# A change to a kernel

A Trainium2 kernel in raw Bass. Each change is traced through the code before it is run; then its result is given, and at the end why.

## The inputs

From the reference program:

~~~python
D_MODEL = 1024
BATCH = 1
SEQ = 512
DEPTH = 2
DEC_BATCH = 1
DEC_SEQ = 32
PAST_LEN = 256
CHUNK = 64
Q_BLOCK = 128
EPS = 1e-6
H_A = 8
A_NOPE = 64
A_ROPE = 32
A_V = 64
Q_LORA = 384
KV_LORA = 256
ROPE_THETA = 10000.0
H_B = 8
D_B = 64
H_C = 8
D_C = 64
H_IDX = 8
D_IDX = 64
TOPK_MAX = 256
NUM_BUCKETS = 32
MAX_DISTANCE = 256
N_BRANCH = 3
MIX_W = 512
D_FF = 2816
IN_SPLITS = (Q_LORA, KV_LORA, A_ROPE,
             H_B * D_B, H_B * D_B, H_B * D_B,
             H_C * D_C, D_C, D_C, H_IDX * D_IDX, D_IDX, H_IDX,
             D_MODEL, D_MODEL, D_MODEL)
IN_OFFSETS = tuple(int(o) for o in np.cumsum(IN_SPLITS)[:-1])
N_IN = int(sum(IN_SPLITS))
kernel_name = 'hybrid_mla_stickbreak_dsa_stream'
_drawn_inputs = setup_inputs
def setup_inputs(seed: int = 0) -> dict:
    key = jax.random.key(seed)
    ks = jax.random.split(key, 24)
    def nrm(k, shape, scale):
        return jax.random.normal(k, shape, jnp.float32) * scale
    def gain(k, shape):
        return 1.0 + 0.02 * jax.random.normal(k, shape, jnp.float32)
    return {
        'x_prompt': nrm(ks[0], (BATCH, SEQ, D_MODEL), 1.0),
        'x_sample': nrm(ks[1], (DEC_BATCH, DEC_SEQ, D_MODEL), 1.0),
        'cache_mla_ckv': nrm(ks[2], (DEPTH, DEC_BATCH, PAST_LEN, KV_LORA), 1.0),
        'cache_mla_krope': nrm(ks[3], (DEPTH, DEC_BATCH, PAST_LEN, A_ROPE), 1.0),
        'cache_sb_k': nrm(ks[4], (DEPTH, DEC_BATCH, PAST_LEN, H_B, D_B), 1.0),
        'cache_sb_v': nrm(ks[5], (DEPTH, DEC_BATCH, PAST_LEN, H_B, D_B), 1.0),
        'cache_dsa_k': nrm(ks[6], (DEPTH, DEC_BATCH, PAST_LEN, D_C), 1.0),
        'cache_dsa_v': nrm(ks[7], (DEPTH, DEC_BATCH, PAST_LEN, D_C), 1.0),
        'cache_dsa_kidx': nrm(ks[8], (DEPTH, DEC_BATCH, PAST_LEN, D_IDX), 1.0),
        'rel_bias': nrm(ks[9], (NUM_BUCKETS, H_C), 0.3),
        'ffn_pre_gain': gain(ks[10], (DEPTH, 2, D_MODEL)),
        'w_ffn_up': nrm(ks[11], (DEPTH, 2, D_MODEL, 2 * D_FF), D_MODEL ** -0.5),
        'w_ffn_down': nrm(ks[12], (DEPTH, 2, D_FF, D_MODEL), D_FF ** -0.5),
        'ffn_post_gain': gain(ks[13], (DEPTH, 2, D_MODEL)),
        'mix_pre_gain': gain(ks[14], (DEPTH, D_MODEL)),
        'w_in': nrm(ks[15], (DEPTH, D_MODEL, N_IN), D_MODEL ** -0.5),
        'mla_q_norm': gain(ks[16], (DEPTH, Q_LORA)),
        'w_mla_uq': nrm(ks[17], (DEPTH, Q_LORA, H_A * (A_NOPE + A_ROPE)), Q_LORA ** -0.5),
        'mla_kv_norm': gain(ks[18], (DEPTH, KV_LORA)),
        'w_mla_ukv': nrm(ks[19], (DEPTH, KV_LORA, H_A * (A_NOPE + A_V)), KV_LORA ** -0.5),
        'w_branch': nrm(ks[20], (DEPTH, N_BRANCH, MIX_W, D_MODEL), MIX_W ** -0.5),
        'w_o': nrm(ks[21], (DEPTH, D_MODEL, D_MODEL), D_MODEL ** -0.5),
        'mix_post_gain': gain(ks[22], (DEPTH, D_MODEL)),
    }
def setup_inputs(seed=0):
    import zlib
    import numpy as np
    out = dict(_drawn_inputs(seed))
    spreads = {}
    factors = {'mla_q_norm': 6.367, 'mla_kv_norm': 2.973}
    for name, (base, spread) in spreads.items():
        noise = np.random.default_rng([zlib.crc32(name.encode()), seed]).standard_normal(out[name].shape)
        drawn = base * np.exp(spread * noise) if base else spread * noise
        out[name] = __import__('jax').numpy.asarray(drawn.astype(out[name].dtype))
    for name, factor in factors.items():
        out[name] = (out[name] * factor).astype(out[name].dtype)
    return out
~~~

## The kernel

This version passes the check below. Parts that the changes do not touch are left out, as marked.

~~~python
import math
from contextlib import ExitStack
import numpy as np
import concourse.bass as bass
from concourse import mybir
F32 = mybir.dt.float32
F32R = mybir.dt.float32r
BF16 = mybir.dt.bfloat16
ALU = mybir.AluOpType
ACT = mybir.ActivationFunctionType
AX_X = mybir.AxisListType.X
P = 128
DEPTH, D, D_FF = 2, 1024, 2816
SEQ, NEW, PAST = 512, 32, 256
TOK = SEQ + NEW
HALF = TOK // 2
NKEY = SEQ + PAST + NEW
# ... lines 18 to 20 left out
H, DH, ROPE = 8, 64, 32
Q_LORA, KV_LORA = 384, 256
MIX = H * DH
KD, KF = D // P, D_FF // P
KQ, KKV = Q_LORA // P, KV_LORA // P
EPS = 1e-6
TOPK = min(256, SEQ // 4)
TOPK_S = min(256, (PAST + NEW) // 4)
# ... lines 29 to 34 left out
W_S = PAST + NEW
SLOT = 2048
NSLOT = 4
CH_FFN = KF + 2 * KD
CH_MIX = 48
CH_LAYER = 2 * CH_FFN + CH_MIX
assert CH_LAYER % NSLOT == 0
# ... lines 42 to 48 stand in the diff
T_FFN = (2 * KF + KD) // 2
T_MIX = 26
T_LAYER = 2 * T_FFN + T_MIX
T_A, T_M, T_B = 0, T_FFN, T_FFN + T_MIX
NORMS = {"pre_a": (0, 0, 8), "post_a": (1, 8, 8), "mix": (2, 16, 8), "q": (3, 24, 3), "kv": (4, 27, 2),
# ... lines 54 to 59 left out
SPREAD = {n: i for i, n in enumerate(("pre_a", "post_a", "mix", "mix_post", "pre_b", "post_b"))}
# ... lines 61 to 69 left out
N_BP = N_HP * NBLK
# ... lines 71 to 84 left out
FILL = [(n, a, b) for n, spans in enumerate(FILLS) for a, b in spans]
TILES = mixer_tiles()
assert len(TILES) == 2 * T_MIX
TILE = {name: i for i, name in enumerate(TILES)}
V_CHUNKS = 4
LATE_TILES = TILES[8:12] + TILES[14:27]
MIX_CHUNKS = ([("w_in", i, 2048, TILES[2 * i + 1]) for i in range(3)]
              + [("w_vb", i, 1024, f"V{i}" if i + 1 < V_CHUNKS else "v1") for i in range(V_CHUNKS)]
              + [("w_in", 3 + i, 2048 if i < 8 else 1024, LATE_TILES[min(2 * i + 1, 16)]) for i in range(9)]
              + [("w_uq", 0, 1536, "uq3"), ("w_uq", 1, 1536, "qs1"), ("w_ukn", 0, 1024, "kA3"), ("w_ukv", 0, 1024, "vA3")]
              + [("w_mg", 3 * n + b, 1536, m) for m, (b, n) in enumerate(MERGES)]
              + [("w_out", i, 2048, f"wo{2 * i + 1}") for i in range(4)])
assert len(MIX_CHUNKS) == CH_MIX
IN_PIECES = ([(i // 2, (i % 2) * 1024, 1024) for i in range(6)] + [(3 + i, 0, 1024) for i in range(V_CHUNKS)]
# ... lines 99 to 105 stand in the diff
    with ExitStack() as ctx:
        def sb(name, shape, dt=F32):
            return ctx.enter_context(nc.sbuf_tensor(name, shape, dt))
# ... lines 109 to 114 stand in the diff
        uT_r = nc.alloc_sbuf_tensor_at("uT_r", [P, KD, TOK], F32R, offset=uT_at)
        ring_at = nc.sbuf_base
        ring = sb("ring", [P, NSLOT, SLOT])
        ring_r = nc.alloc_sbuf_tensor_at("ring_r", [P, NSLOT, SLOT], F32R, offset=ring_at)
# ... lines 119 to 130 left out
        ARENA = 35400
# ... lines 132 to 134 left out
        def region_r(name, at, *shape):
            return nc.alloc_sbuf_tensor_at(name, [P, *shape], F32R, offset=arena_at + 4 * at)
# ... lines 137 to 151 left out
        piece_m = region_r("piece_m", ARENA - 2048, 2, 1024)
        u_norm_m = region(23448, KD, TOK)
        u_lm = region_r("u_lm", 23448, KD, TOK)
        raw_h = region_r("raw_h", 9 * TOK, KD, TOK)
        raw_l = region_r("raw_l", 17 * TOK, KD, TOK)
# ... lines 157 to 160 left out
        kC = region(4032, NKEY)
        qC = region(4832, 4, TOK)
        qB = region(7008, 4, TOK)
        kB = region(9184, 4, NKEY)
        kr = region(12384, NKEY)
        msk = arena[:, 13536:13536 + 784].bitcast(BF16)
        ckv = region(14320, KKV, NKEY)
# ... lines 168 to 173 stand in the diff
        rel = x_flat[:, 0:1024].rearrange("p (a b) -> p a b", a=2)
        rstd_kv = xT[:, 0, :]
        acc = x_flat
        topw, eqv, cum = (x_flat[:, 2688 + 512 * i:3200 + 512 * i] for i in range(3))
# ... lines 178 to 183 left out
        VA = region(0, 7, 512)
        kA = region(9184, 4, NKEY)
# ... lines 186 to 197 left out
        o_l = [region_r(f"o_l{b}", at, 4, TOK) for b, at in enumerate((21272, 7008, 4832))]
        o_h = [region_r(f"o_h{b}", at, 4, TOK) for b, at in enumerate((11360, 27928, 13536))]
        merged_l = region_r("merged_l", 0, KD, TOK)
        merged_h = region_r("merged_h", 15712, KD, TOK)
# ... lines 202 to 205 left out
        S = {n: sem(n) for n in (
            "consts_in", "gain_in", "table_out", "table_in", "xnew", "hready", "sq_ready", "sq_used",
            "root", "inv", "spread", "rstd_in", "yscaled", "cache_in", "rows_out", "y_out", "idx_done", "idx_rel", "idx_acc",
            "sel_ready", "lat_ready", "rope_step", "qr_ready", "dve_step", "act_step", "sb_done", "sb_soft",
            "sb_sp_ready", "sb_cum", "sb_later", "sb_a_ready", "sb_pv", "sb_out", "s_done", "s_read", "bias_ready", "probs_ready",
# ... lines 211 to 217 stand in the diff
        vacated = [sem("tile_vacated0"), sem("tile_vacated1")]
        x_in = [sem(f"x_in{k}") for k in range(KD)]
        loaded = [sem(f"slot_loaded{i}") for i in range(NSLOT)]
        blk = ctx.enter_context(nc.Block())
# ... lines 222 to 244 left out
        def turn_of(name):
            return T_M + TILE[name] // 2
# ... lines 247 to 265 left out
        def _(sp):
            sp.dma_start(gain[:], d["gains"]).then_inc(S["gain_in"], 16)
            def load(src, n, ch):
                slot = ch % NSLOT
                sp.dma_start(ring[:, slot, 0:n], src).then_inc(loaded[slot], 16)
            def one(name, l, i):
                return d[name][bass.ds(l, 1), bass.ds(i, 1)].rearrange("l c p n -> p (l c n)")
            def consumed(l, u, turn):
                sp.wait_ge(done[u], l * T_LAYER + turn + 1)
# ... lines 275 to 305 left out
            def mixer(l):
                sp.wait_ge(S["xnew"], l * 24 + 16)
                sp.dma_start(d["xs"], xT[:]).then_inc(S["x_saved"], 16)
                for k in range(CH_MIX):
# ... lines 310 to 321 left out
                    if k + NSLOT < CH_MIX:
                        name, i, n, _ = MIX_CHUNKS[k + NSLOT]
# ... lines 324 to 336 left out
            for i in range(NSLOT):
                sp.wait_ge(loaded[i], 16 * (DEPTH * CH_LAYER // NSLOT))
        N_CACHE = 7
        @blk.gpsimd
        def _(pool):
# ... lines 342 to 345 left out
            def low(l, p0, i, ch, at, n, buf=piece_m):
                pool.wait_ge(S["w_high"], l * PC_LAYER + p0 + i + 1)
                hi, w = buf[:, ch[1], 0:n].bitcast(F32), ring[:, ch[0] % NSLOT, at:at + n]
                nc.gpsimd.tensor_tensor(ring_r[:, ch[0] % NSLOT, at:at + n], w, hi, ALU.subtract).then_inc(S["w_low"], 1)
# ... lines 350 to 359 left out
            for l in range(DEPTH):
# ... lines 361 to 364 left out
                def lows(a, b):
                    for i in range(a, b):
                        ch, at, n = IN_PIECES[i]
# ... lines 368 to 385 left out
                def evacuated(name):
                    pool.wait_ge(vacated[TILE[name] % 2], l * T_LAYER + turn_of(name) + 3)
                    alone(pool)
                lows(4, 5)
                pool.wait_ge(done[1], l * T_LAYER + turn_of("qI3") + 1)
# ... lines 391 to 409 left out
                pool.dma_start(d["o_kr"][bass.ds(l, 1)].rearrange("l p b -> p (l b)")[:, 0:SEQ], kr[0:ROPE, 0:SEQ]).then_inc(S["rows_out"], 16)
                pool.dma_start(d["o_kr"][bass.ds(l, 1)].rearrange("l p b -> p (l b)")[:, SEQ:TOK], kr[0:ROPE, KEY_NEW:NKEY]).then_inc(S["rows_out"], 16)
                pool.wait_ge(S["lat_ready"], l * 7 + 7)
                alone(pool)
                row("p_ckv", ckv[:, :, 0:SEQ])
                row("s_ckv", ckv[:, :, KEY_NEW:NKEY])
                evacuated("kB3")
                evacuated("kB2")
                row("p_kb", kB[:, :, 0:SEQ])
                row("s_kb", kB[:, :, KEY_NEW:NKEY])
                def split(b, o, n):
                    for k in range(4):
                        alone(pool)
                        nc.gpsimd.tensor_copy(o_h[b][:, k, :], o[:, k, :]).then_inc(S["split"], 1)
                    for k in range(4):
# ... lines 425 to 435 stand in the diff
                pool.wait_ge(S["table_out"], 16)
                alone(pool)
                for h in range(4):
                    pool.dma_start(T5[:, h, :], toeplitz(h, P, 0, 512)).then_inc(S[t5_sem(h)], 16)
                for h in range(H):
                    j, g = h % 4, h // 4
                    pool.dma_start(T5s[32 * j:32 * j + 32, g, :], toeplitz(h, NEW, 128, W_S)).then_inc(S["t5s_in"], 16)
# ... lines 443 to 447 left out
                split(0, qAn, 8)
# ... lines 449 to 455 left out
                        alone(pool)
                        for h in (h0, h0 + 1):
                            pool.dma_start(T5[:, h % 4, :], toeplitz(h, P, 0, 512)).then_inc(S[t5_sem(h)], 16)
                for m in range(2 * KD, N_MERGE):
# ... lines 460 to 466 stand in the diff
        @blk.tensor
        def _(pe):
            mm = nc.tensor.matmul
            pe.sem_inc(vacated[0], 2)
            pe.sem_inc(vacated[1], 2)
# ... lines 472 to 487 left out
            def chunk(l, ch, i=0):
                pe.wait_ge(loaded[ch % NSLOT], (l * (CH_LAYER // NSLOT) + ch // NSLOT + i + 1) * 16)
                return ring[:, ch % NSLOT, :]
            def open_tile(l, u, turn):
                pe.wait_ge(vacated[u], l * T_LAYER + turn + 2)
            def product(u, steps, n=(0, HALF, TOK), first=True, last=True, m=P):
# ... lines 494 to 498 left out
                if last:
                    ins.then_inc(done[u], 1)
# ... lines 501 to 523 left out
            def sum_half(l, norm, b):
                j, q0, K = NORMS[norm]
                at, m = FIRST_HALF[norm]
                n = l * N_FIRST + at + m
                if b == 0:
                    pe.wait_ge(S["root"], l * N_NORM + j + 1)
                    pe.wait_ge(S["sq_used"], l * N_SQ + q0 + K + 2 - m)
                    if norm == "mix_post":
                        pe.wait_ge(S["half_added"], l + 1)
                else:
                    pe.wait_ge(S["sq_used"], l * N_SQ + q0 + K + 1)
# ... lines 535 to 542 left out
                else:
                    pe.wait_ge(S["sq_ready"], l * N_SQ + q0 + K)
                quarters(sq[:, (K - 1) % 2, :], False).then_inc(S["half_sum" if b == 0 else "sq_used"], 1)
# ... lines 546 to 555 left out
            def square_sum(l, norm, k):
                j, q0, K = NORMS[norm]
# ... lines 558 to 562 left out
                if norm in SPREAD:
                    sum_quarters(sq[:, k % 2, :], k == 0, k == K - 1).then_inc(S["sq_used"], 1)
# ... lines 565 to 569 left out
            def split_product(l, u, piece, hs, w_l, x_h, x_l, first=True, last=True, buf=piece_m, filled=None):
                K = len(x_h)
                pe.wait_ge(S["w_high"], piece + 1)
# ... lines 573 to 578 left out
                pe.wait_ge(S["w_low"], piece + 1)
# ... lines 580 to 583 left out
                ins.then_inc(S["half_read"] if not last else filled or done[u], 1)
            def product_of(g, b, w, x, k, start, stop):
                return mm(PS[:, 2 * g + b, 0:HALF], w[:, k * P:k * P + P], x[k][:, HALF * b:HALF * b + HALF], start=start, stop=stop)
            def opening_by_input(l, piece, high, low, x_h, x_l, norm):
                for k in range(KD + LAG):
                    if k < KD:
                        pe.wait_ge(S["u_high"], k + 1)
                        for g in range(2):
                            if k == 0:
                                pe.wait_ge(S["w_high"], piece + g + 1)
# ... lines 594 to 603 left out
                    if k >= LAG:
                        q = k - LAG
                        for g in range(2):
                            if q == 0:
                                pe.wait_ge(S["w_low"], piece + g + 1)
                            for b in range(2):
                                ins = product_of(g, b, low[g], x_h, q, False, q == KD - 1)
                            if q == KD - 1:
                                ins.then_inc(done[g], 1)
                pe.wait_ge(S["root"], l * N_NORM + NORMS[norm][0] + 2)
                pe.wait_ge(S["w_high"], piece + 3)
# ... lines 615 to 618 left out
                pe.wait_ge(S["w_low"], piece + 3)
# ... lines 620 to 622 left out
                ins.then_inc(done[0], 1)
            def opening(l, post, l2, turn, piece, high, low, x_h, x_l, ready_h, ready_l):
# ... lines 625 to 662 left out
                for g in range(3):
# ... lines 664 to 667 left out
                    ins.then_inc(done[g % 2], 1)
            def first_pair(l, piece, w_l, x_h, x_l, ready, buf, units=(0, 1)):
                for k in range(KD + LAG):
                    if k < KD:
                        pe.wait_ge(S[ready[0]], ready[1] + k + 1)
                        for g in range(2):
                            if k == 0:
                                pe.wait_ge(S["w_high"], piece + g + 1)
# ... lines 676 to 679 left out
                    if k >= LAG:
                        q = k - LAG
                        for g in range(2):
                            if q == 0:
                                pe.wait_ge(S["w_low"], piece + g + 1)
# ... lines 685 to 687 left out
                            if q == KD - 1:
                                ins.then_inc(done[g], 1)
            def ffn(l, t0, c0, p0, pre, post, h0):
# ... lines 691 to 697 left out
                w_l = (ring_r[:, c0 % NSLOT, 0:1024], ring_r[:, c0 % NSLOT, 1024:2048], ring_r[:, (c0 + 1) % NSLOT, 0:1024])
# ... lines 699 to 707 left out
                for g in range(2):
                    pe.wait_ge(vacated[g], l * T_LAYER + t0 + 3)
# ... lines 710 to 718 left out
                pe.wait_ge(vacated[1], l * T_LAYER + t0 + 11 + 2)
                def down(u, turn, n, ch):
                    open_tile(l, u, turn)
                    for kh in range(2):
                        if kh and u == 0:
                            pe.wait_ge(vacated[1], l * T_LAYER + t0 + KF + 2)
# ... lines 725 to 733 left out
                for b in range(2):
                    span = slice(HALF * b, HALF * b + HALF)
                    for kh in range(2):
                        piece = l * PC_LAYER + p0 + 2 * KF + 2 * (KD - 1) + kh
                        w_l = ring_r[:, (c0 + KF + 2 + kh) % NSLOT, :]
                        pe.wait_ge(S["w_high"], piece + 1)
# ... lines 740 to 747 left out
                        pe.wait_ge(S["w_low"], piece + 1)
# ... lines 749 to 751 left out
                        if kh == 1:
                            ins.then_inc(done[1] if b else S["half_done"], 1)
# ... lines 754 to 758 left out
            def mixer(l):
                ch = CH_M
                u_h, u_lo = [uT_r[:, k, :] for k in range(KD)], [u_lm[:, k, :] for k in range(KD)]
                def tile(name, steps, **kw):
                    t = TILE[name]
                    open_tile(l, t % 2, T_M + t // 2)
                    product(t % 2, steps, **kw)
                def split_tile(name, x_h, x_l, chunk_of, at):
                    t, piece = TILE[name], PIECE_OF[name]
# ... lines 768 to 775 left out
                for name in ("qI0", "qI2"):
                    pe.wait_ge(vacated[0], l * T_LAYER + turn_of(name) + 3)
# ... lines 778 to 786 left out
                for i in range(4):
                    piece = 6 + i
                    slot, at, _ = IN_PIECES[piece]
                    w_h, w_l = piece_m[:, piece % 2, :], ring_r[:, (ch + slot) % NSLOT, at:at + 1024]
                    pe.wait_ge(S["w_high"], l * PC_LAYER + PC_M + piece + 1)
# ... lines 792 to 796 left out
                    pe.wait_ge(S["w_low"], l * PC_LAYER + PC_M + piece + 1)
                    for s in range(5):
# ... lines 799 to 801 left out
                        if i == 3 and s == 1:
                            ins.then_inc(done[TILE["v0"] % 2], 1)
                    ins.then_inc(S["v_step"] if i < 3 else done[TILE["v1"] % 2], 1)
                    if i == 0:
                        pe.wait_ge(vacated[TILE["vw"] % 2], l * T_LAYER + turn_of("vw") + 3)
                        pe.wait_ge(S["rstd_mix"], l + 1)
# ... lines 808 to 812 left out
                pe.wait_ge(S["qi_scaled"], l * 5 + 5)
                for p in range(16):
# ... lines 815 to 817 left out
                    for e in range(2):
                        mm(PS[:, 6 + e, 0:w], qI[64 * e:64 * e + 64, h // 2, P * s:P * s + P], kI[64 * e:64 * e + 64, k0:k0 + w],
                           start=True, stop=True).then_inc(S["idx_done"], 1)
                    tile_span(l, f"qC{p // 4}", u_h, u_lo, IN_PIECES[10 + p // 4], 12 * (p % 4), 12 * (p % 4) + 12)
                for i, name in enumerate(("kr", "krs")):
                    tile(name, [(cst[64:96, 6 + i, :], vw_f[64:96, 0:TOK])])
                for name in LATE_TILES[4:]:
                    split_tile(name, u_h, u_lo, *IN_PIECES[PIECE_OF[name]][:2])
                    if name in ("ql1", "ql2", "kv0"):
                        square_sum(l, "q", ("ql1", "ql2", "kv0").index(name))
                    if name in ("qB0", "qB1"):
                        square_sum(l, "kv", ("qB0", "qB1").index(name))
# ... lines 830 to 857 stand in the diff
                alone(pe)
                pe.sem_inc(done[TILE["pad"] % 2], 1)
                pe.sem_inc(vacated[TILE["pad"] % 2], 1)
                pe.wait_ge(S["qr_ready"], l * 2 + 2)
# ... lines 862 to 880 left out
                for b in range(2):
                    for n in (KD - 2, KD - 1):
# ... lines 883 to 885 left out
                        piece = l * PC_LAYER + PC_M + PIECE_OF[f"wo{n}"]
                        w_l = ring_r[:, (ch + OUT_PIECES[n][0]) % NSLOT, OUT_PIECES[n][1]:OUT_PIECES[n][1] + 1024]
                        pe.wait_ge(S["w_high"], piece + 1)
# ... lines 889 to 893 left out
                        pe.wait_ge(S["w_low"], piece + 1)
                        for k in range(KD):
                            ins = product_of(u, b, w_l, m_h, k, False, k == KD - 1)
                        ins.then_inc(done[u] if b else S["half_done"], 1)
                        if b == 1 and u == 0:
                            spread_half(l, "mix_post", 0)
            def tile_span(l, name, x_h, x_l, at, a, e):
                t, piece = TILE[name], l * PC_LAYER + PC_M + PIECE_OF[name]
                u, hs = t % 2, PIECE_OF[name] % 2
                w_l = ring_r[:, (CH_M + at[0]) % NSLOT, at[1]:at[1] + 1024]
                if a == 0:
                    pe.wait_ge(vacated[u], l * T_LAYER + T_M + t // 2 + 2)
                    pe.wait_ge(S["w_high"], piece + 1)
                for j in range(a, e):
                    if j == 4 * KD:
                        pe.wait_ge(S["w_low"], piece + 1)
                    if j < 4 * KD:
                        k = j // 4
                        w, x = piece_m[:, hs, k * P:k * P + P], (x_h, x_l)[j // 2 % 2]
                    else:
                        k = j // 2 - 2 * KD
                        w, x = w_l[:, k * P:k * P + P], x_h
                    ins = mm(PS[:, 2 * u + j % 2, 0:HALF], w, x[k][:, HALF * (j % 2):HALF * (j % 2) + HALF], start=j < 2,
                             stop=j >= 6 * KD - 2)
                    if j == 6 * KD - 1:
# ... lines 919 to 925 stand in the diff
                    j, K = (i, KD) if gate else (i - 48, 4)
                    x_h, x_l = (uT_r, u_lm) if gate else (o_h[b], o_l[b])
                    hs = 0 if gate else 1
                    half = slice(HALF * (j % 2), HALF * (j % 2) + HALF)
                    if j == 0:
                        pe.wait_ge(S["w_high"], piece + hs + 1)
                        if i == 48:
                            if b < 2:
                                pe.wait_ge(S["split"], l * 16 + (16 if b == 0 else 8))
                            else:
                                pe.wait_ge(S["split_c"], l * 2 + 2)
                    if j == 4 * K:
                        pe.wait_ge(S["w_low"], piece + hs + 1)
# ... lines 939 to 947 left out
            def branch_b(l):
                nb, npv = l * N_BU, l * (N_BP + 1)
                rows = (NEW, P, P)
                def scores(u):
# ... lines 952 to 963 left out
                    else:
                        kt = 2 - (u - N_BP)
# ... lines 966 to 1022 left out
            def sample_values(l):
                rows = (NEW, P, P)
                for hp in range(N_HP):
                    for u in (N_BU - 1, N_BU - 2, N_BU - 3):
                        m, kt = rows[u - N_BP], 2 - (u - N_BP)
# ... lines 1028 to 1033 left out
            def attend(l, c):
                V = (VA, VC)[c]
                def scores(q):
# ... lines 1037 to 1042 left out
                    if s < 4:
                        qs = slice(P * s, P * s + P)
# ... lines 1045 to 1134 left out
        def _(act):
# ... lines 1136 to 1144 left out
            def root(l, norm, dst=rstd[:], bank=4):
                j, q0, K = NORMS[norm]
                act.wait_ge(S["sq_used"], l * N_SQ + q0 + K + 2)
                if norm in SPREAD:
                    src = PS[:, 4, 0:QUARTER] if (l, norm) == (0, "pre_a") else PS[:, 6, HALF:HALF + QUARTER]
                    A(root_q, src, ACT.Sqrt, scale=1.0 / (K * P), bias=eps_c[:]).then_inc(S["root"], 1)
# ... lines 1151 to 1153 left out
            def root_half(l, norm, b):
                j, q0, K = NORMS[norm]
                if b == 0:
                    act.wait_ge(S["half_sum"], passage(l, norm) + 1)
                else:
                    act.wait_ge(S["sq_used"], l * N_SQ + q0 + K + 2)
# ... lines 1160 to 1162 left out
            def filled(l, u, turn):
                act.wait_ge(done[u], l * T_LAYER + turn + 1)
            def evac_half(l, norm, y, n, b, turn, scale):
# ... lines 1166 to 1173 left out
                A(y[:, n, span], PS[:, 2 * u + b, 0:HALF], ACT.Copy, scale=scale).then_inc(S["half_copied"] if b == 0 else vacated[u], 1)
            def next_input(l, norm, k, b):
# ... lines 1176 to 1182 left out
                A(dst[:, k, span], xT[:, k, span], ACT.Copy, scale=g_of(l2, NORMS[pre][1] + k)).then_inc(S["half_high" if b == 0 else full], 1)
# ... lines 1184 to 1203 left out
            def high(ch, i, hs, at, n, l, buf=piece_m):
                act.wait_ge(loaded[ch % NSLOT], (l * (CH_LAYER // NSLOT) + ch // NSLOT + i + 1) * 16)
                A(buf[:, hs, 0:n], ring[:, ch % NSLOT, at:at + n], ACT.Copy).then_inc(S["w_high"], 1)
# ... lines 1207 to 1211 left out
            def ffn(l, t0, c0, pre, post, v, following):
# ... lines 1213 to 1216 left out
                if l == 0 and v == 0:
                    act.wait_ge(S["gain_in"], 16)
                    for k in range(KD):
                        act.wait_ge(S["xnew"], k + 1)
                        A(uT_r[:, k, 0:TOK], xT[:, k, :], ACT.Copy, scale=g_of(l, c + k)).then_inc(S["u_high"], 1)
                        square(l, pre, k, xT[:, k, :])
                root(l, pre)
                if l == 0 and v == 0:
                    act.wait_ge(S["tab_ps"], 1)
                    A(topw_tab[0:H, :].rearrange("p (a b) -> p a b", a=2), PS[0:H, 6:8, 0:320], ACT.Copy).then_inc(S["tab_sb"], 1)
# ... lines 1227 to 1231 left out
                A(rstd[:].rearrange("p (a b) -> p a b", a=2), unit(3)[:, :, 0:HALF], ACT.Copy).then_inc(S["rstd_in"], 1)
                def silu(f, j):
                    act.wait_ge(vacated[0], l * T_LAYER + t0 + f + 3)
# ... lines 1235 to 1261 left out
                for n in range(KD):
# ... lines 1263 to 1269 left out
                    if n < KD - 1:
                        act.wait_ge(S["half_read"], q * KD + n + 1)
                        high(c0 + KF + 2 * n + 2, 0, 0, 0, PIECE, l, piece_h)
                    filled(l, u, t0 + KF + n // 2)
                    if n < KD - 1:
                        high(c0 + KF + 2 * n + 3, 0, 1, 0, PIECE, l, piece_h)
                    square(l, post, n, unit(u)[:, :, 0:HALF])
                    A(y_f[:, n, :].rearrange("p (a b) -> p a b", a=2), unit(u)[:, :, 0:HALF], ACT.Copy).then_inc(vacated[u], 1)
            def mixer(l):
                def high_in(i):
# ... lines 1280 to 1287 stand in the diff
                def high_input(k):
                    act.wait_ge(S["u_norm"], l * KD + k + 1)
                    A(uT_r[:, k, :], u_norm_m[:, k, :], ACT.Copy).then_inc(S["u_high"], 1)
                def unit_of(name):
                    return TILE[name] % 2
                def evac(name):
                    t = TILE[name]
                    u = t % 2
                    filled(l, u, T_M + t // 2)
                    if name in PIECE_OF and PIECE_OF[name] > 3:
                        high_in(PIECE_OF[name] + 2)
                    return u
                def to_keys(name, dst, at_hand=False):
                    u = unit_of(name) if at_hand else evac(name)
                    A(dst[:, 0:HALF], PS[:, 2 * u, 0:HALF], ACT.Copy)
                    A(dst[:, HALF:SEQ], PS[:, 2 * u + 1, 0:SEQ - HALF], ACT.Copy)
                    A(dst[:, KEY_NEW:NKEY], PS[:, 2 * u + 1, SEQ - HALF:HALF], ACT.Copy).then_inc(vacated[u], 1)
                def to_queries(name, dst, scale=1.0, at_hand=False):
                    u = unit_of(name) if at_hand else evac(name)
                    A(dst.rearrange("p (a b) -> p a b", a=2), unit(u)[:, :, 0:HALF], ACT.Copy, scale=scale).then_inc(vacated[u], 1)
                def to_blocks(name, dst, u):
                    e = evac(name)
                    A(dst[:, 0:HALF], PS[:, 2 * u, 0:HALF], ACT.Copy)
                    A(dst[:, HALF:SEQ], PS[:, 2 * u + 1, 0:SEQ - HALF], ACT.Copy)
                    A(dst[:, SEQ:SEQ + P].rearrange("p (a b) -> p a b", a=4),
                      PS[:, 2 * u + 1, SEQ - HALF:HALF].unsqueeze(1).broadcast_to([P, 4, NEW]), ACT.Copy).then_inc(vacated[e], 1)
# ... lines 1314 to 1332 left out
                ins.then_inc(vacated[u], 1)
# ... lines 1334 to 1345 left out
                for n in range(2):
# ... lines 1347 to 1350 left out
                    A(VB[:, 2 * n:2 * n + 2, :], unit(u), ACT.Copy).then_inc(vacated[u], 1)
                act.wait_ge(S["x_saved"], 16 * (l + 1))
                i = 0
                for s in range(1, 5):
                    _, w = keys(s)
# ... lines 1356 to 1363 left out
                for i in range(KQ):
                    u = evac(f"ql{i}")
                    square(l, "q", i, unit(u)[:, :, 0:HALF])
                    to_queries(f"ql{i}", ql[:, i, :], at_hand=True)
                for i in range(KKV):
                    u = evac(f"kv{i}")
                    square(l, "kv", i, unit(u)[:, :, 0:HALF])
                    to_keys(f"kv{i}", ckv[:, i, :], at_hand=True)
                root(l, "q")
                for i in range(4):
                    to_queries(f"qB{i}", qB[:, i, :], scale=DH ** -0.5)
                    if i == 2:
                        act.wait_ge(S["idx_acc"], l * 32 + 34)
                        root(l, "kv", rstd_kv, 6)
# ... lines 1378 to 1390 stand in the diff
                for i, kts in enumerate(VA_KEYS):
                    u = evac(f"vA{i}")
# ... lines 1393 to 1400 stand in the diff
                attend(l, 1)
                for m in range(2 * KD, N_MERGE):
                    gate(l, m)
                    branch(l, m)
                act.preload_act_table_set("sqrt_and_others")
                for n in range(KD - 2):
                    u = evac(f"wo{n}")
                    square(l, "mix_post", n, unit(u)[:, :, 0:HALF], scale=0.5)
                    to_queries(f"wo{n}", y_m[:, n, :], scale=0.5, at_hand=True)
                first_high(l, CH_B)
                third_high(l, CH_B)
                pass_on(l, "mix_post", y_m, turn_of("wo7"), 0.5)
            def gate(l, m):
# ... lines 1414 to 1417 left out
                if m + 1 < N_MERGE:
                    high(CH_M + 21 + m, 0, 0, 0, 1024, l)
                else:
                    high(CH_M + OUT_PIECES[0][0], 0, 0, OUT_PIECES[0][1], OUT_PIECES[0][2], l)
            def branch(l, m):
                act.wait_ge(S["br_done"], l * N_MERGE + m + 1)
                if m + 1 < N_MERGE:
# ... lines 1425 to 1431 stand in the diff
                act.preload_act_table_set("natural_log_exp_and_others")
                def extent(u):
                    return (P, P * (u % 4 + 1)) if u < N_BP else (rows[u - N_BP], P)
                def soft(u):
                    m, w = extent(u)
                    e = sb_e[u % 2][0:m, :, 0:w]
                    act.wait_ge(S["sb_done"], nb + u + 1)
                    if u >= 2:
                        act.wait_ge(S["sb_sp_ready"], nb + u - 1)
                    A(e, PS[0:m, pair_bank(u):pair_bank(u) + 2, 0:w], ACT.Abs).then_inc(S["act_step"], 1)
                    act.wait_ge(S["act_step"], st + 2 * u + 1)
                    A(e, e, ACT.Exp, scale=-1.0).then_inc(S["act_step"], 1)
                    act.wait_ge(S["act_step"], st + 2 * u + 2)
                    A(e, e, ACT.Ln, bias=1.0).then_inc(S["sb_soft"], 1)
                def weights(u):
                    m, w = extent(u)
                    act.wait_ge(S["sb_cum"], nb + u + 1)
                    if u >= 4:
                        act.wait_ge(S["sb_pv"], npv + (u - 3 if u < N_BP else N_BP - 2) + 1)
                    A(stick_weights(u)[0:m], PS[0:m, pair_bank(u):pair_bank(u) + 2, 0:w], ACT.Exp).then_inc(S["sb_a_ready"], 1)
                def out_pair(p):
                    act.wait_ge(S["sb_pv"], npv + 4 * p + 5)
                    A(qB[:, p, 0:SEQ], PS[:, 4 + p % 2, :], ACT.Copy).then_inc(S["sb_out"], 1)
                for v in range(N_BU + 2):
                    if v >= 2:
                        weights(v - 2)
                    if v < N_BU:
# ... lines 1459 to 1464 stand in the diff
                    n, b, w = step_of(l, c, q), step_of(l, c, q) % 2, keys(STEPS[q][1])[1]
                    x = probs[n % 3]
                    act.wait_ge(S["bias_ready"], n + 1)
                    if c == 0:
# ... lines 1469 to 1480 left out
                def out_pair(p):
                    g = 5 * (2 * l + c) + p
                    act.wait_ge(S["pv_done"], step_of(l, c, min(4 * p + 3, N_STEP - 1)) + 3)
                    if p < 4:
                        A(dst[:, p, 0:SEQ], PS[:, 4 + g % 2, :], ACT.Copy).then_inc(S["branch_out"], 1)
                    else:
                        A(dst[:, :, SEQ:TOK], PS[:, 4 + g % 2, 0:P].rearrange("p (a b) -> p a b", a=4),
                          ACT.Copy).then_inc(S["branch_out"], 1)
                def dense(i):
                    fill, _, b = FILL[i]
# ... lines 1491 to 1514 left out
        def _(dve):
# ... lines 1516 to 1536 left out
            def pre_norm(l, norm, v, u_f, u_lo):
                rstd_of(l, norm)
                c0 = NORMS[norm][1]
                def rest(k):
                    dve.wait_ge(S["u_high"], (l * 3 + v) * KD + k + 1)
                    V.tensor_tensor(u_lo[:, k, 0:TOK], u_f[:, k, 0:TOK], uT_r[:, k, 0:TOK].bitcast(F32), ALU.subtract).then_inc(S["hready"], 1)
# ... lines 1543 to 1548 left out
            def split_first(k):
                dve.wait_ge(S["u_high"], k + 1)
                V.scalar_tensor_tensor(out=u_l[:, k, :], in0=xT[:, k, :], scalar=g_of(0, NORMS["pre_a"][1] + k),
                                       in1=uT_r[:, k, 0:TOK].bitcast(F32), op0=ALU.mult, op1=ALU.subtract).then_inc(S["hready"], 1)
            def split_next(l, norm, b, k):
# ... lines 1554 to 1559 left out
                else:
                    dve.wait_ge(S["xnew"], 8 + n * KD + k + 1)
                    if pre == "mix":
                        dve.wait_ge(S["raw_high"], l * KD + k + 1)
# ... lines 1564 to 1566 left out
                V.scalar_tensor_tensor(out=lo[:, k, span], in0=xT[:, k, span], scalar=g_of(l2, NORMS[pre][1] + k),
                                       in1=hi[:, k, span].bitcast(F32), op0=ALU.mult, op1=ALU.subtract).then_inc(S["half_low" if b == 0 else full], 1)
            def post_norm(l, norm, y, half):
                n, m = passage(l, norm), FIRST_HALF[norm][1]
                j, c0, _ = NORMS[norm]
# ... lines 1572 to 1617 left out
            def filled(l, u, turn):
                dve.wait_ge(done[u], l * T_LAYER + turn + 1)
# ... lines 1620 to 1647 left out
                V.tensor_copy(halves(rstd[:]), unit(3)[:, :, 0:HALF]).then_inc(S["rstd_mix"], 1)
# ... lines 1649 to 1655 left out
                V.tensor_tensor(x, x, rstd[:, 0:SEQ].unsqueeze(1).broadcast_to([P, 4, SEQ]), ALU.mult).then_inc(S["qi_scaled"], 1)
                for i in range(4):
                    x = qI[:, i, SEQ:SEQ + P].rearrange("p (a b) -> p a b", a=4)
                    V.tensor_tensor(x, x, rstd[:, SEQ:TOK].unsqueeze(1).broadcast_to([P, 4, NEW]), ALU.mult).then_inc(S["qi_scaled"], 1)
# ... lines 1660 to 1770 left out
            def branch_b(l):
                nb = l * N_BU
                rows = (NEW, P, P)
                for at in (0, 896):
                    ins = V.memset(sb_s[:, :, at:at + P], 0.0)
                link(l, ins)
                for u in range(N_BU):
                    m, w = (P, P * (u % 4 + 1)) if u < N_BP else (rows[u - N_BP], P)
                    dve.wait_ge(S["sb_soft"], nb + u + 1)
                    if u >= 3:
                        dve.wait_ge(S["sb_cum"], nb + (u - 2 if u < N_BP else N_BP - 1))
                    V.scalar_tensor_tensor(out=soft_plus(u)[0:m], in0=PS[0:m, pair_bank(u):pair_bank(u) + 2, 0:w], scalar=0.0,
                                           in1=sb_e[u % 2][0:m, :, 0:w], op0=ALU.max, op1=ALU.add).then_inc(S["sb_sp_ready"], 1)
                    if u < N_BP and u % 4 in (1, 2):
                        before = sb_s[:, :, 0:256] if u % 4 == 1 else sb_s[:, :, 896:1280]
                        n = l * 2 * N_HP + 2 * (u // 4) + u % 4
                        dve.wait_ge(S["sb_sp_ready"], nb + u + 1)
                        if u % 4 == 2:
                            dve.wait_ge(S["sb_later"], n - 1)
                        V.tensor_tensor(later_keys(u % 4 + 1), soft_plus(u), before, ALU.add).then_inc(S["sb_later"], 1)
                    if u < N_BP:
                        select_round(l, 3, u)
                dve.wait_ge(S["sb_out"], l * 5 + 5)
# ... lines 1794 to 1878 left out
def kernel(**inputs):
# ... lines 1880 to 1882 left out
    L = DEPTH
    onehot, cst, ropes = shape_constants()
    at = np.concatenate([[0], np.cumsum([384, 256, 32, 512, 512, 512, 512, 64, 64, 512, 64, 8, 1024, 1024, 1024])])
# ... lines 1886 to 1899 left out
    uq = a["w_mla_uq"].reshape(L, KQ, P, H * 96)
# ... lines 1901 to 1964 left out
~~~

## The check

Each version is built for the chip and then run in the instruction-level simulator with its race detector on. The run must end, and the outputs must be finite and agree with the reference within bounds. A version can fail by a data race, a semaphore race, a deadlock, NaN or inf, wrong values, a read of memory that it has not written, or a refusal by the build. The simulator fills memory that was never written with NaN and refuses most reads of bytes that still belong to an earlier tile.

## Change 1, to the kernel above

~~~diff
--- before.py
+++ after.py
@@ -42,7 +42,9 @@
 CH_A, CH_M, CH_B = 0, CH_FFN, CH_FFN + CH_MIX
 PC_FFN = 2 * KF + 2 * KD
 N_IN = 27
-PC_MIX = N_IN + 48 + 8
+N_LAT = 6
+N_G = N_IN + N_LAT
+PC_MIX = N_G + 48 + 8
 PC_A, PC_M, PC_B = 0, PC_FFN, PC_FFN + PC_MIX
 PC_LAYER = 2 * PC_FFN + PC_MIX
 PIECE = 1408
@@ -99,7 +101,9 @@
              + [(7 + i // 2, (i % 2) * 1024, 1024) for i in range(17)])
 assert len(IN_PIECES) == N_IN
 OUT_PIECES = [(44 + i // 2, (i % 2) * 1024, 1024) for i in range(KD)]
-PIECE_OF = {t: i for i, t in enumerate(TILES[:6])} | {t: 10 + i for i, t in enumerate(LATE_TILES)} | {f"wo{n}": N_IN + 48 + n for n in range(KD)}
+PIECE_OF = {t: i for i, t in enumerate(TILES[:6])} | {t: 10 + i for i, t in enumerate(LATE_TILES)} | {f"wo{n}": N_G + 48 + n for n in range(KD)}
+LAT_PIECES = [(16, 0, 768), (16, 768, 768), (17, 0, 768), (17, 768, 768), (18, 0, 1024), (19, 0, 1024)]
+assert len(LAT_PIECES) == N_LAT
 V_DONE = {f"V{i}": i + 1 for i in range(V_CHUNKS - 1)}
 VA_KEYS = [(0, 1), (2, 3), (4, 5), (6,)]
 def build(nc, d):
@@ -109,6 +113,7 @@
         def sem(name):
             return ctx.enter_context(nc.semaphore(name))
         PS = ctx.enter_context(nc.psum_tensor("PS", [P, 8, 512], F32))
+        x_at = (nc.sbuf_base + 31) // 32 * 32
         xT = sb("xT", [P, KD, TOK])
         uT_at = nc.sbuf_base
         uT = sb("uT", [P, KD, TOK])
@@ -168,6 +173,9 @@
         qI = region(15920, 4, SEQ + P)
         ql = region(15920, KQ, TOK)
         rope_t = region(17552, TOK)
+        ql_h, ql_l = region_r("ql_h", 30280, KQ, TOK), region_r("ql_l", 15920, KQ, TOK)
+        ckv_h = [region_r("ckv_h0", 31912, NKEY), nc.alloc_sbuf_tensor_at("ckv_h1", [P, NKEY], F32R, offset=x_at + 4 * TOK)]
+        ckv_l = region_r("ckv_l", 14320, KKV, NKEY)
         kI = region(18480, NKEY)
         wI = region(19280, 5, H)
         x_flat = xT[:].rearrange("p a b -> p (a b)")
@@ -211,7 +219,7 @@
             "pt_done", "pt_copied", "pv_done", "rinv_ready", "norm_ready", "branch_out", "t5_in01", "t5_in2", "t5_in3", "t5s_in",
             "merge_ready", "merge_step", "gate_done", "gate_out", "br_done", "br_out", "x_saved", "x_back", "init_ready", "tab_ps", "tab_sb", "u_norm", "u_high",
             "w_high", "w_low", "half_read", "gate_step", "v_step", "split", "split_c", "vw_turned", "rows_ki", "silu_done", "ropes_in", "masks_ready",
-            "raw_high", "raw_low", "rstd_mix", "qi_scaled",
+            "lat_split", "raw_high", "raw_low", "rstd_mix", "qi_scaled",
             "half_done", "half_copied", "half_sq", "half_added", "half_sum", "half_root", "half_inv", "half_spread", "half_yscaled", "half_xnew",
             "half_high", "half_low", "half_squares")}
         done = [sem("tile_done0"), sem("tile_done1")]
@@ -425,11 +433,35 @@
                         pool.wait_ge(S["split"], l * 16 + n + k + 1)
                         nc.gpsimd.tensor_tensor(o_l[b][:, k, :], o[:, k, :], o_h[b][:, k, :].bitcast(F32), ALU.subtract).then_inc(S["split"], 1)
                 def gate_low(m):
-                    low(l, PC_M, N_IN + 2 * m, (CH_M + 20 + m, 0), 0, 1024)
+                    low(l, PC_M, N_G + 2 * m, (CH_M + 20 + m, 0), 0, 1024)
                 def branch_low(m):
-                    low(l, PC_M, N_IN + 1 + 2 * m, (CH_M + 20 + m, 1), 1024, 512)
+                    low(l, PC_M, N_G + 1 + 2 * m, (CH_M + 20 + m, 1), 1024, 512)
+                def lat_low(i):
+                    ch, at, n = LAT_PIECES[i]
+                    low(l, PC_M, N_IN + i, (CH_M + ch, i % 2), at, n)
+                for k in range(KQ):
+                    nc.gpsimd.tensor_copy(ql_h[:, k, :], ql[:, k, :]).then_inc(S["lat_split"], 1)
+                for k in range(KQ):
+                    pool.wait_ge(S["lat_split"], l * 10 + k + 1)
+                    nc.gpsimd.tensor_tensor(ql_l[:, k, :], ql[:, k, :], ql_h[:, k, :].bitcast(F32), ALU.subtract).then_inc(S["lat_split"], 1)
+                for k in range(KKV):
+                    nc.gpsimd.tensor_copy(ckv_h[k][:], ckv[:, k, :]).then_inc(S["lat_split"], 1)
+                pool.wait_ge(S["rows_out"], 16 * (l * 12 + 12))
+                for k in range(KKV):
+                    pool.wait_ge(S["lat_split"], l * 10 + 6 + k + 1)
+                    nc.gpsimd.tensor_tensor(ckv_l[:, k, :], ckv[:, k, :], ckv_h[k][:].bitcast(F32), ALU.subtract).then_inc(S["lat_split"], 1)
+                lat_low(0)
+                lat_low(1)
                 pool.wait_ge(S["sb_out"], l * 5 + 5)
-                split(1, qB, 0)
+                lat_low(2)
+                for k in range(4):
+                    nc.gpsimd.tensor_copy(o_h[1][:, k, :], qB[:, k, :]).then_inc(S["split"], 1)
+                lat_low(3)
+                for k in range(4):
+                    pool.wait_ge(S["split"], l * 16 + k + 1)
+                    nc.gpsimd.tensor_tensor(o_l[1][:, k, :], qB[:, k, :], o_h[1][:, k, :].bitcast(F32), ALU.subtract).then_inc(S["split"], 1)
+                lat_low(4)
+                lat_low(5)
                 gate_low(0)
                 branch_low(0)
                 pool.wait_ge(S["qr_ready"], l * 2 + 2)
@@ -460,7 +492,7 @@
                     gate_low(m)
                     branch_low(m)
                 for n, (ch, at, m) in enumerate(OUT_PIECES):
-                    low(l, PC_M, N_IN + 48 + n, (CH_M + ch, n % 2), at, m)
+                    low(l, PC_M, N_G + 48 + n, (CH_M + ch, n % 2), at, m)
                 ffn(l, PC_B, CH_B)
             pool.wait_ge(S["rows_out"], 16 * 12 * DEPTH)
             pool.wait_ge(S["rows_ki"], 16 * 2 * DEPTH)
@@ -830,28 +862,46 @@
                 for name in ("v0", "v1", "kB2", "kB3"):
                     pe.wait_ge(vacated[TILE[name] % 2], l * T_LAYER + turn_of(name) + 3)
                 branch_b(l)
-                pe.wait_ge(S["lat_ready"], l * 7 + 3)
+                lat = l * PC_LAYER + PC_M + N_IN
+                def latent_tile(name, piece, at, x_h, x_l, n):
+                    t, K = TILE[name], len(x_h)
+                    u, (slot, w_at, _) = t % 2, LAT_PIECES[piece]
+                    w_l = ring_r[:, (ch + slot) % NSLOT, w_at + at:w_at + at + K * P]
+                    open_tile(l, u, T_M + t // 2)
+                    pe.wait_ge(S["w_high"], lat + piece + 1)
+                    for k in range(K):
+                        for x in (x_h[k], x_l[k]):
+                            for b in range(2):
+                                mm(PS[:, 2 * u + b, 0:n], piece_m[:, piece % 2, at + k * P:at + k * P + P], x[:, n * b:n * b + n],
+                                   start=k == 0 and x is x_h[0], stop=False)
+                    pe.wait_ge(S["w_low"], lat + piece + 1)
+                    for k in range(K):
+                        for b in range(2):
+                            ins = mm(PS[:, 2 * u + b, 0:n], w_l[:, k * P:k * P + P], x_h[k][:, n * b:n * b + n], start=False, stop=k == K - 1)
+                    ins.then_inc(done[u], 1)
+                pe.wait_ge(S["lat_split"], l * 10 + 6)
                 for i in range(8):
-                    w = chunk(l, ch + 16 + i // 4)
-                    at = (i % 4) * KQ * P
-                    tile(TILES[27 + i], [(w[:, at + k * P:at + k * P + P], ql[:, k, :]) for k in range(KQ)])
+                    latent_tile(TILES[27 + i], i // 2, (i % 2) * KQ * P, [ql_h[:, k, :] for k in range(KQ)], [ql_l[:, k, :] for k in range(KQ)], HALF)
                     if i == 0:
                         sample_values(l)
-                pe.wait_ge(S["lat_ready"], l * 7 + 7)
-                w = chunk(l, ch + 18)
+                pe.wait_ge(S["lat_split"], l * 10 + 10)
+                c_l = [ckv_l[:, k, :] for k in range(KKV)]
                 for i in range(4):
-                    tile(f"kA{i}", [(w[:, (i * KKV + k) * P:(i * KKV + k + 1) * P], ckv[:, k, :]) for k in range(KKV)],
-                         n=(0, NKEY // 2, NKEY))
-                w = chunk(l, ch + 19)
+                    latent_tile(f"kA{i}", 4, i * KKV * P, [ckv_h[k][:] for k in range(KKV)], c_l, NKEY // 2)
+                w_l = ring_r[:, (ch + 19) % NSLOT, 0:1024]
+                pe.wait_ge(S["w_high"], lat + 6)
+                pe.wait_ge(S["w_low"], lat + 6)
                 for i, kts in enumerate(VA_KEYS):
                     t = TILE[f"vA{i}"]
                     u = t % 2
                     open_tile(l, u, T_M + t // 2)
                     for b, kt in enumerate(kts):
-                        m = P if kt < 6 else NEW
+                        at = P * kt if kt < 6 else NKEY - P
                         for k in range(KKV):
-                            ins = mm(PS[0:m, 2 * u + b, :], ckv[:, k, P * kt:P * kt + m], w[:, k * 512:k * 512 + 512],
-                                     start=k == 0, stop=k == KKV - 1)
+                            w = slice(512 * k, 512 * k + 512)
+                            mm(PS[:, 2 * u + b, :], ckv_h[k][:, at:at + P], piece_m[:, 1, w], start=k == 0, stop=False)
+                            mm(PS[:, 2 * u + b, :], c_l[k][:, at:at + P], piece_m[:, 1, w], start=False, stop=False)
+                            ins = mm(PS[:, 2 * u + b, :], ckv_h[k][:, at:at + P], w_l[:, w], start=False, stop=k == KKV - 1)
                     ins.then_inc(done[u], 1)
                 for name in ("vA2", "vA3"):
                     pe.wait_ge(vacated[TILE[name] % 2], l * T_LAYER + turn_of(name) + 3)
@@ -919,7 +969,7 @@
                         ins.then_inc(done[u], 1)
             def merge_span(l, m, u, a, e):
                 b = MERGES[m][0]
-                piece = l * PC_LAYER + PC_M + N_IN + 2 * m
+                piece = l * PC_LAYER + PC_M + N_G + 2 * m
                 w_l = ring_r[:, (CH_M + 20 + m) % NSLOT, :]
                 for i in range(a, e):
                     gate = i < 48
@@ -1280,8 +1330,11 @@
                     if i < N_IN:
                         ch, at, n = IN_PIECES[i]
                         high(CH_M + ch, 0, i % 2, at, n, l, piece_f if i in (4, 5) else piece_m)
-                    elif N_IN + 48 <= i < N_IN + 48 + KD:
-                        ch, at, n = OUT_PIECES[i - N_IN - 48]
+                    elif N_IN <= i < N_G:
+                        ch, at, n = LAT_PIECES[i - N_IN]
+                        high(CH_M + ch, 0, (i - N_IN) % 2, at, n, l)
+                    elif N_G + 48 <= i < N_G + 48 + KD:
+                        ch, at, n = OUT_PIECES[i - N_G - 48]
                         high(CH_M + ch, 0, (i - N_IN) % 2, at, n, l)
                 root(l, "mix")
                 high_in(3)
@@ -1378,13 +1431,19 @@
                 for i in range(4):
                     to_keys(f"kB{i}", kB[:, i, :])
                 act.wait_ge(S["rows_ki"], 16 * (l * 2 + 2))
-                branch_b(l)
+                branch_b(l, high_in)
                 act.wait_ge(S["rows_out"], 16 * (l * 12 + 12))
                 for i in range(4):
+                    if i % 2:
+                        filled(l, unit_of(f"uq{i}"), turn_of(f"uq{i}"))
+                        high_in(N_IN + 2 + i // 2)
                     to_queries(f"uq{i}", qAn[:, i, :])
                     if i == 0:
                         act.wait_ge(S["sb_pv"], l * (N_BP + 1) + N_BP + 2)
                         A(qB[:, :, SEQ:TOK], PS[:, 4, 0:P].rearrange("p (a b) -> p a b", a=4), ACT.Copy).then_inc(S["sb_out"], 1)
+                for g in range(2):
+                    filled(l, unit_of(f"qs{g}"), turn_of(f"qs{g}"))
+                    high_in(N_IN + 4 + g)
                 for i in range(4):
                     u = evac(f"kA{i}")
                     A(kA[:, i, :].rearrange("p (a b) -> p a b", a=2), unit(u)[:, :, 0:NKEY // 2], ACT.Copy).then_inc(vacated[u], 1)
@@ -1393,8 +1452,7 @@
                     if len(kts) == 2:
                         A(VA[:, kts[0]:kts[0] + 2, :], unit(u), ACT.Copy).then_inc(vacated[u], 1)
                     else:
-                        m = P if kts[0] < 6 else NEW
-                        A(VA[0:m, kts[0], :], PS[0:m, 2 * u, :], ACT.Copy).then_inc(vacated[u], 1)
+                        A(VA[0:NEW, kts[0], :], PS[P - NEW:P, 2 * u, :], ACT.Copy).then_inc(vacated[u], 1)
                 high(CH_M + 20, 0, 0, 0, 1024, l)
                 high(CH_M + 20, 0, 1, 1024, 512, l)
                 attend(l, 0)
@@ -1425,7 +1483,7 @@
                     high(CH_M + 21 + m, 0, 1, 1024, 512, l)
                 else:
                     high(CH_M + OUT_PIECES[1][0], 0, 1, OUT_PIECES[1][1], OUT_PIECES[1][2], l)
-            def branch_b(l):
+            def branch_b(l, high_in):
                 nb, st, npv = l * N_BU, l * 2 * N_BU, l * (N_BP + 1)
                 rows = (NEW, P, P)
                 alone(act)
@@ -1459,6 +1517,8 @@
                         soft(v)
                     if v >= 7 and v % 4 == 3:
                         out_pair((v - 7) // 4)
+                    if v in (12, 16):
+                        high_in(N_IN + (v - 12) // 4)
             def attend(l, c):
                 dst = (qAn, qC)[c]
                 def softmax(q):
~~~

### Trace

Step 1. The hunks, in order.
- Constants: N_LAT = 6, N_G = 33, PC_MIX = 33+48+8 = 89. PIECE_OF for wo moves to N_G+48+n. LAT_PIECES covers chunks 16 to 19.
- Buffers: x_at, ql_h, ql_l, ckv_h (half arena, half over xT), ckv_l. New semaphore lat_split.
- Pool: gate_low and branch_low are rebased, lat_low is new, the splits of ql and ckv are new, split(1, qB, 0) is unrolled with lat_low between its parts, and the out-piece lows are rebased.
- PE: latent_tile replaces the fp32 tile calls for uq, qs and kA. vA uses three products and a full 128-row tile at NKEY-P. merge_span is rebased.
- ACT: high_in gains the range N_IN..N_G. The mixer calls high_in around uq and qs. branch_b takes high_in and calls it at v = 12 and 16. The vA3 evacuation reads PS[96:128].

Step 2. Piece numbers and halves. Gate m is piece 33+2m in half 0 and branch m is 34+2m in half 1. Out piece n is 81+n, and ACT uses (81+n-27)%2 = n%2, which matches Pool's `n % 2`. Latent piece i uses (i-N_IN)%2 = i%2 on ACT, `i % 2` in lat_low and `piece % 2` in latent_tile. These three agree. The input pieces use the half i%2 of the absolute index, so piece 25 is in half 1 and piece 26 in half 0. Latent piece 27 goes to half 0 and 28 to half 1, so the alternation breaks between 26 and 27, and both sit in half 0. The question is who orders the overwrite.

Step 3. Every caller of high_in that can pass an index in N_IN..N_G. In branch_b, `if v in (12, 16): high_in(N_IN + (v - 12) // 4)` gives 27 and 28. In the mixer, uq1 gives 29, uq3 gives 30, and qs0 and qs1 give 31 and 32. That is six calls for six pieces. But evac also calls it: `if name in PIECE_OF and PIECE_OF[name] > 3: high_in(PIECE_OF[name] + 2)`. LATE_TILES are TILES[8:12] + TILES[14:27], 17 names at pieces 10 to 26. The last thirteen, TILES[14:27], have room for exactly ql0-2, kv0-1, qB0-3 and kB0-3, in the order in which ACT evacuates them. So kB2 is piece 25 and kB3 is piece 26.
- kB1, piece 24: high_in(26), half 0, as before.
- kB2, piece 25: high_in(27).
- kB3, piece 26: high_in(28).
Before the change, 27 and 28 met neither branch of high_in (27 < 27 is false, and 75 <= 27 is false), so these calls did nothing. Now `elif N_IN <= i < N_G` is true for both, and each emits a real high. The old no-op has become a write.

Step 4. The write at kB2, in numbers. `to_keys(f"kB{i}", kB[:, i, :])` with i = 2 runs evac: filled waits for done of kB2, tile 25, unit 1. Then high(CH_M+16, 0, 0, 0, 768) waits only `act.wait_ge(loaded[ch % NSLOT], ...)` and writes piece_m[:, 0, 0:768]. Chunk 16 follows chunk 12 into its ring slot. Chunk 12's last tile is LATE_TILES[11] = qB2, several tiles back, so the load can be in long before and does not order this write after kB3.
What does PE do then? The next tile is kB3, tile 26, unit 0. `for name in LATE_TILES[4:]: split_tile(...)` issues it straight after kB2. The inside of split_tile is partly left out, but its piece is 26, whose high half ACT wrote with i%2 = 0, so PE reads piece_m[:, 0, 0:1024]. Its unit was last used by kB1, so open_tile needs vacated[0] from kB1, not anything from kB2's evacuation. PE may therefore be in kB3's products over piece_m[:, 0] while ACT overwrites columns 0 to 767 with w_uq values. No printed wait of ACT at that point names done[0] for kB3.

Step 5. Does another reader add an order? Pool's low for piece 26 waits w_high and reads `buf[:, ch[1], 0:n]`, half 0, as the subtrahend. ACT waits for no w_low before this write, and done of kB2 covers Pool only through piece 25's w_low. So Pool's read of half 0 is also unordered against the write. If kB3's reads come late, they also take wrong weights. For high_in(28) at kB3, half 1 was last read by kB2, which has finished; that write is ordered.

Step 6. Counts of w_high. ACT now emits pieces 27 and 28 at kB2 and kB3, then again at v = 12 and 16. That is eight latent increments a layer where PC_LAYER counts six. Every later wait, such as `pe.wait_ge(S["w_high"], lat + piece + 1)` for piece 2, is met two increments early: 29+1 = 30 counted pieces are reached by the second copy of 28. So Pool can read half 0 for latent piece 2 before or during its write. This is a second fault, later in time, and it repeats with a larger surplus in layer 1. The surplus makes waits pass early and does not make them hang.
The repeated high at v = 12 also rewrites half 0 while lat_low(0), already released by the early increment, may read it.

Step 7. The remaining places, briefly.
- Arena: ql_h takes 30280..31912, ckv_h0 31912..32712, and piece_m starts at 33352. No overlap. o_h[1] ends at 27928+2176 = 30104, below ql_h.
- ckv_h1 starts at x_at+4*TOK, so it covers x_flat 544..1344. rel covers 0..1024 of the same bytes. Pool's writer follows lat_ready 7; the last use of rel and acc stands in left-out lines, so this stays open.
- ql_l lies over ql in place. Each subtract waits `lat_split` for its copy, reads and writes the same elements, and Pool alone works there. ckv_l waits rows_out 12, so the DMAs out of ckv have read it.
- vA3: keys 672 to 799 land on rows 0 to 127, and row 96 is key 768. `PS[P - NEW:P]` to VA[0:NEW] selects the right 32 keys, with both starts on a multiple of 32.
- latent_tile for kA has K = 2 and n = 400, within one 512-column bank. Starts are true only for k = 0 with the high operand, one per bank.
- qB split: copies reach l*16+1..4 before the four subtracts wait k+1, and the total stays 8.

Step 8. Weighing. The earliest and surest fault is ACT's overwrite of piece_m[:, 0] after kB2 in layer 0, against PE's and Pool's reads of piece 26 for kB3. No semaphore orders them and a race detector is on. The early w_high counts follow and would give more races, and wrong values if only the numbers were looked at. The forecast is a failure by a data race in SBUF.

Verdict before the run: it fails with a data race (chance of passing: 4 in 100).

### Result

The version failed with a data race.

~~~text
RaceCondition: Single-core race (core 0)
WRITE(piece_m_58) without proper synchronization with prior op READ(piece_m_58) which is PE instruction #4525, but this WRITE is only synchronized with PE instructions through #4521.
Prior Instruction I-4998 :  PE Matmult out=[dt.float32@PS_set+512:[[4096, 128], [1, 272]]] in=[dt.float32r@u_lm_59_set+272:[[4352, 128], [1, 272]], dt.float32r@piece_m_58_set:[[2048, 128], [1, 128]]] start_tensor_calc=False stop_tensor_calc=False tile_size=(128, 128) tile_position=(0, 0) 
Current Instruction I-19567 : ACT Activation wait:S[slot_loaded2]>=224 out=[dt.float32r@piece_m_58_set:[[2048, 128], [1, 768]]] in=[dt.float32@ring_set+4096:[[8192, 128], [1, 768]], 0, 1, 0] func=ActivationFunctionType.Copy  update:S[w_high]++1
~~~

## Trying a fix

Steps 3 and 4 found this fault: I-19567, waiting slot_loaded2 for 224, is chunk 16's high at kB2's evacuation; PE #4525 is kB3's fourth product, bank 1. Step 6's surplus counts share its root, so evac must skip latent pieces; branch_b emits them.

~~~diff
--- before.py
+++ after.py
@@ -1348,5 +1348,5 @@
                     u = t % 2
                     filled(l, u, T_M + t // 2)
-                    if name in PIECE_OF and PIECE_OF[name] > 3:
+                    if name in PIECE_OF and PIECE_OF[name] > 3 and not N_IN <= PIECE_OF[name] + 2 < N_G:
                         high_in(PIECE_OF[name] + 2)
                     return u
~~~

Pieces 27 and 28 are now written only at v = 12 and 16, after ACT has waited for kB2 and kB3, whose last products followed Pool's lows. Latent w_high increments return to six a layer, and the wo pieces still pass. The risk is a hidden fault: ckv_h1 lies over x_flat 544 to 1344 while select_round(l, 3, u) runs, and ql_h is written during branch B. Those users stand in left-out lines, so a pass is only somewhat likelier than not. Chance of passing: 64 in 100.

The patched version passed the check.

The run confirms that skipping indices 27 and 28 in `evac` ends the race; that it also ends the surplus follows from the code, since the run prints no counts. The patched version was not run on a chip. The patch cures the fault and gives up nothing: all six latent highs remain. "PE #4525 is kB3's fourth product" is inferred from the message's operands (bank 1, the second half of `u_lm`'s first row block, the first 128 columns of half 0) and from its distance of four from #4521, since the loop inside `split_tile` is left out. One pass does not prove the reuse of `x_flat` by `ckv_h1`, which no run tested alone.

## Why change 1 failed

The rule, from the code and the message, is that a half may be refilled only after a wait covering its last reader. `evac` kept it because p + 2 has the parity of p; counting halves from `N_IN` breaks that parity. Before the change, the next printed fill was the gate's, after the waits for vA. A chip could be harmed too: engines synchronize only through semaphores (not run).

The trace in hindsight. Steps 3 and 4 decided it, with the right pair and the right call. Step 6 is false where, for latent piece 2, it says the count 30 is "reached by the second copy of 28". Pieces 0 to 28 give 29 increments, so the second copy of 27, at v = 12, is the thirtieth; the second copy of 28 is the thirty-first. Its surplus of two a layer is correct, and the patched version does not have it. Step 5's unordered Pool read is sound but is not what the message names. Step 4 rested partly on the unprinted inside of `split_tile`; the message supports that read. The doubt in step 7 about `ckv_h1` over `rel` is settled for the simulator only, by the pass of the patched version.

To carry over. When a range that a helper used to ignore gains a branch, list every existing caller that can pass an index in that range, and check each new write against the last reader of its buffer half and each new increment against the semaphore's totals.
